# A change to a kernel

A Trainium2 kernel in Tile. Each change is traced through the code before it is run; then its result is given, and at the end why.

## The inputs

From the reference program:

~~~python
D_MODEL = 2048
BATCH = 1
SEQ = 512
DEPTH = 1
D_MIX = D_MODEL
D_RNN = D_MIX // 2
RNN_BLOCKS = 16
RNN_BLOCK = D_RNN // RNN_BLOCKS
CONV_WIDTH = 4
LRU_C = 8.0
MLA_HEADS = 8
QK_NOPE = 128
QK_ROPE = 64
V_HEAD = 128
D_ATT = MLA_HEADS * V_HEAD
Q_LORA = 512
KV_LORA = 512
ROPE_THETA = 10000.0
Q_BLOCK = 128
EPS = 1e-6
IN_SPLITS = (D_RNN, D_RNN, Q_LORA, KV_LORA, QK_ROPE, D_ATT)
D_IN = D_RNN + D_RNN + Q_LORA + KV_LORA + QK_ROPE + D_ATT
ADA_SCALE = 0.5
kernel_name = "hymba_rglru_mla_adaln_layer"
_drawn_inputs = setup_inputs
def setup_inputs(seed: int = 0) -> dict:
    key = jax.random.key(seed)
    ks = jax.random.split(key, 24)
    f32 = jnp.float32
    nrm = lambda k, shape, s: jax.random.normal(k, shape, f32) * s
    gain = lambda k, n: 1.0 + 0.02 * jax.random.normal(k, (DEPTH, n), f32)
    x = jax.random.normal(ks[0], (BATCH, SEQ, D_MODEL), f32)
    c = jax.random.normal(ks[1], (BATCH, D_MODEL), f32)
    offsets = jax.random.randint(ks[2], (BATCH, 1), 0, 1024, dtype=jnp.int32)
    positions = offsets + jnp.arange(SEQ, dtype=jnp.int32)[None, :]
    u = jax.random.uniform(ks[3], (DEPTH, D_RNN), f32, 0.9, 0.999)
    sl = u ** (1.0 / LRU_C)
    lru_lambda = jnp.log(sl) - jnp.log1p(-sl)
    return {
        "x": x,
        "c": c,
        "positions": positions,
        "w_ada": nrm(ks[4], (DEPTH, D_MODEL, 3 * D_MODEL), ADA_SCALE * D_MODEL ** -0.5),
        "b_ada": nrm(ks[5], (DEPTH, 3 * D_MODEL), 0.01),
        "w_in": nrm(ks[6], (DEPTH, D_MODEL, D_IN), D_MODEL ** -0.5),
        "conv_w": nrm(ks[7], (DEPTH, CONV_WIDTH, D_RNN), CONV_WIDTH ** -0.5),
        "conv_b": nrm(ks[8], (DEPTH, D_RNN), 0.01),
        "w_rg_a": nrm(ks[9], (DEPTH, RNN_BLOCKS, RNN_BLOCK, RNN_BLOCK), RNN_BLOCK ** -0.5),
        "b_rg_a": nrm(ks[10], (DEPTH, D_RNN), 0.01),
        "w_rg_x": nrm(ks[11], (DEPTH, RNN_BLOCKS, RNN_BLOCK, RNN_BLOCK), RNN_BLOCK ** -0.5),
        "b_rg_x": nrm(ks[12], (DEPTH, D_RNN), 0.01),
        "lru_lambda": lru_lambda,
        "q_a_norm": gain(ks[13], Q_LORA),
        "w_uq": nrm(ks[14], (DEPTH, Q_LORA, MLA_HEADS * (QK_NOPE + QK_ROPE)), Q_LORA ** -0.5),
        "kv_a_norm": gain(ks[15], KV_LORA),
        "w_ukv": nrm(ks[16], (DEPTH, KV_LORA, MLA_HEADS * (QK_NOPE + V_HEAD)), KV_LORA ** -0.5),
        "q_norm_nope": gain(ks[17], QK_NOPE),
        "q_norm_rope": gain(ks[18], QK_ROPE),
        "k_norm_nope": gain(ks[19], QK_NOPE),
        "k_norm_rope": gain(ks[20], QK_ROPE),
        "w_out": nrm(ks[21], (DEPTH, D_MIX, D_MODEL), D_MIX ** -0.5),
    }
def setup_inputs(seed=0):
    import zlib
    import numpy as np
    out = dict(_drawn_inputs(seed))
    spreads = {}
    factors = {'b_ada': 5.21,
     'conv_b': 8.0,
     'b_rg_a': 200.0,
     'b_rg_x': 64.0,
     'q_a_norm': 8.0,
     'w_uq': 3.6,
     'kv_a_norm': 8.0,
     'q_norm_nope': 8.0,
     'q_norm_rope': 8.0,
     'k_norm_nope': 8.0,
     'k_norm_rope': 8.0}
    for name, (base, spread) in spreads.items():
        noise = np.random.default_rng([zlib.crc32(name.encode()), seed]).standard_normal(out[name].shape)
        drawn = base * np.exp(spread * noise) if base else spread * noise
        out[name] = __import__('jax').numpy.asarray(drawn.astype(out[name].dtype))
    for name, factor in factors.items():
        out[name] = (out[name] * factor).astype(out[name].dtype)
    return out
~~~

## The kernel

This version passes the check below. Parts that the changes do not touch are left out, as marked.

~~~python
import itertools
import math
from contextlib import ExitStack, nullcontext
import numpy as np
import concourse.bass as bass
import concourse.bacc as bacc
import concourse.tile as tile
from concourse import mybir
from concourse.bass_utils import run_bass_kernel_spmd
F32 = mybir.dt.float32
F32R = mybir.dt.float32r
BF16 = mybir.dt.bfloat16
I32 = mybir.dt.int32
AF = mybir.ActivationFunctionType
ALU = mybir.AluOpType
AX = mybir.AxisListType
P = 128
S = 512
D = 2048
NK = D // P
NT = S // P
CHUNKS = ((0, 2), (2, 2), (4, 5), (9, 7))
KRS = ((0, 4), (4, 5), (9, 7))
EPS = 1e-6
MLA_H = 8
WIDE = (3, 2, 2)
NARROW = (6, 3, 3)
NPRE = 1
NPOST = 2
NU = 24
NS = 8
NRB = 8
GROUP = (4, 2, 1, 1)
RSTEPS = {1: 4, 2: 5, 3: 6, 4: 12, 5: 14, 6: 14, 7: 15, 8: 15}
MORDER = tuple(range(8)) + tuple(range(20, 24)) + tuple(range(16, 20)) + tuple(range(8, 16)) + tuple(range(24, 32))
TK = (7, 10, 10, 10, 10)
GSTART = 20
XSTEPS = (36, 40)
P0 = 8
SETUP = (2, 6)
WARM = (6, 0)
SQ_V = (1, 3, 5, 7)
EV_V = (2, 5, 8, 17)
NACC = 6
GRATE = 1.1
BANKS = dict(u=(0, 1, 3), f=(2,), sc=(4, 5), tp=(6,), op=(6,), tq=(7,), oa=(2, 3, 0, 1, 7, 4, 5, 6))
QUOTA = (13, 6, 5, 6, 10)
MAGIC = 12582912.0
C_BADA, C_CW, C_CB, C_BA, C_BX, C_LAM, C_QA, C_KVA, NVEC = 0, 48, 80, 88, 96, 104, 112, 116, 120
R_QN, R_KN, R_QR, R_KR, R_IF, R_ID, R_MK, NROW = 0, 128, 256, 320, 384, 416, 544, 672
TWO_PI = 2.0 * math.pi
def _cut(v, q):
    return round(v / q) * q
P1C = _cut(TWO_PI, 2.0 ** -9)
P2C = _cut(TWO_PI - P1C, 2.0 ** -21)
P3C = TWO_PI - P1C - P2C
def _mod2pi(v):
    return v - round(v / TWO_PI) * TWO_PI
C20, C8 = _mod2pi(2.0 ** 20), _mod2pi(256.0)
C20H, C8H = _cut(C20, 2.0 ** -9), _cut(C8, 2.0 ** -9)
INV_FREQ = np.array([
# ... lines 62 to 70 left out
def body(ctx, nc, tc, a):
    V, G, A, PE, DMA = nc.vector, nc.gpsimd, nc.scalar, nc.tensor, nc.sync
    last_tab = [None]
    def act(out, in_, func, **kw):
        return A.activation(out=out, in_=in_, func=func, **kw)
    def tab(out, in_, func, **kw):
        if last_tab[0] is None:
            i = act(out, in_, func, **kw)
        else:
            with tc.issue_after(last_tab[0]):
                i = act(out, in_, func, **kw)
        last_tab[0] = i.ins if hasattr(i, "ins") else i
        return i
    def stt(out, in0, scalar, in1, op0, op1, **kw):
        return V.scalar_tensor_tensor(out=out, in0=in0, scalar=scalar, in1=in1, op0=op0, op1=op1, **kw)
    mark = [None]
    def behind():
        return tc.issue_after(mark[0]) if mark[0] is not None else nullcontext()
    def ins_of(i):
        return i.ins if hasattr(i, "ins") else i
    def ts(o, i, s1, s2, o0, o1=None):
        if s2 is None:
            return V.tensor_scalar(out=o, in0=i, scalar1=s1, scalar2=None, op0=o0)
        return V.tensor_scalar(out=o, in0=i, scalar1=s1, scalar2=s2, op0=o0, op1=o1)
    def tt(o, x, y, op):
        return V.tensor_tensor(out=o, in0=x, in1=y, op=op)
    def split(hi, lo, src):
        act(hi, src, AF.Copy)
        return tt(lo, src, hi.bitcast(F32), ALU.subtract)
    def mm(out, lhsT, rhs, start, stop, **kw):
        return PE.matmul(out=out, lhsT=lhsT, rhs=rhs, start=start, stop=stop, **kw)
    def mm3(out, wh, wl, xh, xl, start, stop, **kw):
        mm(out, wh, xh, start, False, **kw)
        mm(out, wh, xl, False, False, **kw)
        mm(out, wl, xh, False, stop, **kw)
    def cols(i):
        return slice(i * P, (i + 1) * P)
    def mm_hi(out, wh, c0, xs, start, **kw):
        for i, (xh, xl) in enumerate(xs):
            mm(out, wh[:, cols(c0 + i)], xh, start and i == 0, False, **kw)
            mm(out, wh[:, cols(c0 + i)], xl, False, False, **kw)
    def mm_lo(out, wl, c0, xs, stop, **kw):
        for i, (xh, _) in enumerate(xs):
            last = mm(out, wl[:, cols(c0 + i)], xh, False, stop and i == len(xs) - 1, **kw)
        return last
    def mm3s(out, wh, wl, xs, start, stop):
        mm_hi(out, wh, 0, xs, start)
        mm_lo(out, wl, 0, xs, stop)
    def run(gen):
        for _ in gen:
            pass
    ctx.enter_context(tc.manual_schedule(engines={mybir.EngineType.SP}))
    cst = ctx.enter_context(tc.tile_pool(name="cst", bufs=1))
    pj = ctx.enter_context(tc.tile_pool(name="pj", bufs=1))
    big = ctx.enter_context(tc.tile_pool(name="big", bufs=1))
    psp = ctx.enter_context(tc.tile_pool(name="psp", bufs=1, space=bass.MemoryType.PSUM))
    wctx = ExitStack()
    WT = ("wraw", "whi", "wlo")
    wpool = [[wctx.enter_context(tc.tile_pool(name=t, bufs=1)) for t in WT], 2 * S, WIDE]
    p1ctx = ExitStack()
    p1 = p1ctx.enter_context(tc.tile_pool(name="p1", bufs=1))
    cyc = {}
    def banks(**kinds):
        for kind, lst in kinds.items():
            cyc[kind] = itertools.cycle(lst)
    def bank(kind, name):
        return psp.tile([P, S], F32, tag=f"b{next(cyc[kind])}", name=name)
    banks(mm=(0, 1, 2, 3, 4, 5), aux=(6, 7))
    def pjt(n, dt=F32, name=None):
        return pj.tile([P, S], dt, tag=f"pj{n}", name=name or f"pj{n}")
    def bigt(n, name, dt=F32):
        return big.tile([P, 2, S], dt, tag=f"B{n}", name=name)
    raws = itertools.cycle((None, None, None, 16, 17))
    def wtile(tag, name, dt=F32R):
        pools, n, bufs = wpool
        i = WT.index(tag)
        return pools[i].tile([P, n], dt, tag=tag, name=name, bufs=bufs[i])
    def wraw():
        n = next(raws) if wpool[1] > S and extra_raw[0] else None
        return wtile("wraw", "wraw", F32) if n is None else bigt(n, "wraw").rearrange("p k s -> p (k s)")
    extra_raw = [True]
    wlast = [None]
    def wload(src, n, after=None):
        raw = wraw()
        DMA.dma_start(out=raw[:, :n], in_=src)
        hi, lo = wtile("whi", "whi"), wtile("wlo", "wlo")
        act(hi[:, :n], raw[:, :n], AF.Copy)
        with tc.issue_after(after) if after is not None else nullcontext():
            wlast[0] = ins_of(tt(lo[:, :n], raw[:, :n], hi[:, :n].bitcast(F32), ALU.subtract))
        return hi, lo
    NB = 18
    vec = cst.tile([P, NVEC], F32, name="vec")
    row = cst.tile([P, NROW], F32, name="row")
    pos_i = cst.tile([P, NT], I32, name="pos_i")
    ident = row[:, R_ID:R_ID + P]
    ones = cst.tile([P, P], F32, name="ones")
    mhalf = cst.tile([P, 8], F32, name="mhalf")
    mod = cst.tile([P, 48], F32, name="mod")
    modh = cst.tile([P, 48], F32, name="modh")
    rl = cst.tile([P, 2, 2, NT], F32, name="rl")
    qtab = cst.tile([P, 2, NT, 64], F32, name="qtab")
    ktab = pjt(33, F32, "ktab").rearrange("p (f i c) -> p f i c", f=2, i=NT)
    sp8 = cst.tile([P, 8], F32, name="sp8")
    nsp8 = cst.tile([P, 8], F32, name="nsp8")
    kst_h = cst.tile([P, S], F32R, name="kst_h")
    kst_l = cst.tile([P, S], F32R, name="kst_l")
    ccol = p1.tile([P, NK], F32, name="ccol")
    A.dma_start(out=ccol, in_=a["ccol"])
    c4i = bigt(6, "c4i").rearrange("p k s -> p (k s)")[0:4, :S + 4]
    A.dma_start(out=c4i, in_=a["c4i"])
    c4, id4 = c4i[:, :S], c4i[:, S:]
    V.memset(ones, 1.0)
    V.memset(mhalf, -0.5)
    def rsq(out, ss, scale, n):
        G.tensor_scalar(out=out, in0=ss, scalar1=scale, scalar2=EPS, op0=ALU.mult, op1=ALU.add)
        G.tensor_tensor(out=out, in0=out, in1=mhalf[:, :n], op=ALU.pow)
    cb = p1.tile([P, 4, S], F32, name="cb")
    ch, cl = (pjt(9 + i, F32R, f"c4{n}")[0:4] for i, n in enumerate("hl"))
    sel = pjt(11, F32R, "sel")[0:4].rearrange("p (q o) -> p q o", q=4)
    junk = p1.tile([P, S], BF16, name="junk")
    V.memset(junk, 1.0)
    banks(cps=(0, 1, 2, 3), mr=(4, 5), un=(6, 4, 5, 0, 1, 2, 3), aux=(7,))
    junk_ps = bank("aux", "junk_ps")
    pe_last = [None]
    def chain(f):
        with tc.issue_after(pe_last[0]) if pe_last[0] is not None else nullcontext():
            i = f()
        pe_last[0] = ins_of(i)
        return i
    def warm(n):
        for _ in range(n):
            chain(lambda: mm(junk_ps, junk[:, :P], junk, True, True))
    xt = {}
    xn = [0]
    def xslot(name):
        n = xn[0]
        xn[0] += 1
        return pjt((36, 37, 34, 35)[n % 4], F32, name)
    def xload(k, keep=False):
        xt[k] = pjt(34 + k, F32, f"x{k}") if keep else xslot(f"x{k}")
        DMA.dma_start(out=xt[k], in_=a["x"][k])
    ttr_last = [None]
    def ttr(t, cv, j, first, last):
        with behind():
            ttr_last[0] = V.tensor_tensor_reduce(
                out=t, in0=t, in1=cv, op0=ALU.mult, op1=ALU.add, scale=1.0,
                scalar=vec[:, C_BADA + j:C_BADA + j + 1] if first else modh[:, j:j + 1],
                accum_out=(mod if last else modh)[:, j:j + 1])
    def ada(j, parts=(4,)):
        t = p1.tile([P, 4, S], F32, tag="ada", name="ada", bufs=3)
        n0 = 0
        for w in parts:
            c = slice(n0, n0 + w)
            DMA.dma_start(out=t[:, c], in_=a["ada"][j][:, n0 * S:(n0 + w) * S].rearrange("p (k s) -> p k s", k=w))
            ttr(t[:, c], cb[:, c], j, n0 == 0, n0 + w == 4)
            n0 += w
            yield
    def setup_rope():
        t2 = bigt(NK - 1, "rt")
        rt = [t2[:, i] for i in range(2)]
        tmp = lambda nm: rt["abcde".index(nm) // 4][:, cols("abcde".index(nm) % 4)]
        posf = cst.tile([P, NT], F32, name="posf")
        V.tensor_copy(out=posf, in_=pos_i)
        ang, nn, n2, xx, kk = tmp("a"), tmp("b"), tmp("c"), tmp("d"), tmp("e")
        for i in range(NT):
            ts(ang[:, i * 32:(i + 1) * 32], row[:, R_IF:R_IF + 32], posf[:, i:i + 1], None, ALU.mult)
        def rnd(o, i, s):
            ts(o, i, s, MAGIC, ALU.mult, ALU.add)
            ts(o, o, -MAGIC, None, ALU.add)
        def fma(o, i, s, o2):
            stt(o, i, s, o2, ALU.mult, ALU.add)
# ... lines 242 to 257 left out
        for c in (P1C, P2C, P3C):
            fma(xx, kk, -c, xx)
        ts(xx, xx, 3.1415925, -3.1415925, ALU.min, ALU.max)
        sn, cs = nn, n2
        tab(sn, xx, AF.Sin)
        tab(cs, xx, AF.Sin, scale=0.5)
        tt(cs, cs, cs, ALU.mult)
        ts(cs, cs, -2.0, 1.0, ALU.mult, ALU.add)
        sm = (128 + 64) ** -0.5
        ts(row[:, R_QN:R_QN + P], row[:, R_QN:R_QN + P], sm, None, ALU.mult)
        ts(row[:, R_QR:R_QR + 64], row[:, R_QR:R_QR + 64], sm, None, ALU.mult)
        for t, g0 in ((qtab, R_QR), (ktab, R_KR)):
            for f, sc in enumerate((cs, sn)):
                for hf in range(2):
                    gv = row[:, g0 + 32 * hf:g0 + 32 * hf + 32].rearrange("p (o c) -> p o c", o=1)
                    tt(t[:, f, :, 32 * hf:32 * hf + 32], sc.rearrange("p (i c) -> p i c", i=NT),
                       gv.broadcast_to([P, NT, 32]), ALU.mult)
    def setup_sp():
        lam = vec[:, C_LAM:C_LAM + 8]
        tmp = lambda nm: cst.tile([P, 8], F32, name="sp" + nm)
        ab, s, y, y2, acc, rc = (tmp(x) for x in "abcdef")
        ts(rc, lam, -1.0, None, ALU.mult)
        tt(ab, lam, rc, ALU.max)
        tab(s, ab, AF.Sigmoid, scale=-1.0)
        ts(rc, s, -1.0, 2.0, ALU.mult, ALU.add)
        V.reciprocal(out=rc, in_=rc)
        tt(y, s, rc, ALU.mult)
        tt(y2, y, y, ALU.mult)
        V.memset(acc, 1.0 / 17.0)
        for kx in range(7, -1, -1):
            tt(acc, acc, y2, ALU.mult)
            ts(acc, acc, 1.0 / (2 * kx + 1), None, ALU.add)
        tt(acc, acc, y, ALU.mult)
        ts(rc, lam, -1.0, 0.0, ALU.mult, ALU.max)
        ts(rc, rc, 8.0, None, ALU.mult)
        stt(sp8, acc, 16.0, rc, ALU.mult, ALU.add)
        ts(nsp8, sp8, -1.0, None, ALU.mult)
    ss8 = p1.tile([P, 8], F32, name="ss8")
    sqj, sqv = (bigt(n, "sqj").rearrange("p k s -> p (k s)") for n in (15, 14))
    def xsq(n):
        i, j = n // 2, n % 2
        t = bigt((2, 3, 8, 9, 10, 11, 12, 13)[n], "xtok").rearrange("p k s -> p (k s)")
        DMA.dma_start(out=t, in_=a["xtok"][i][:, j * 1024:(j + 1) * 1024])
        s = ss8[:, j * 4 + i:j * 4 + i + 1]
        if n in SQ_V:
            with behind():
                V.tensor_tensor_reduce(out=sqv, in0=t, in1=t, op0=ALU.mult, op1=ALU.add, scale=1.0, scalar=0.0,
                                       accum_out=s)
        else:
            act(sqj, t, AF.Square, accum_out=s)
    hh, hl = {}, {}
    KT0 = CHUNKS[0][1]
    XR, GR, QC, KVC, GA, KR = 0, 8, 16, 20, 24, 32
    wu = [pjt(24 + i, F32, "wu") for i in range(NU // 4)]
    def wu_load(n):
        DMA.dma_start(out=wu[n], in_=a["winu"][n])
    m0 = [bigt(4 + q, "m0").rearrange("p k s -> p (k s)").rearrange("p (b f) -> p b f", b=8) for q in range(2)]
    for q in range(4):
        DMA.dma_start(out=m0[q // 2][:, 4 * (q % 2):4 * (q % 2) + 4], in_=a["ada0"][:, 4 * q:4 * q + 4])
    xt[0] = pjt(30, F32, "x0")
    DMA.dma_start(out=xt[0], in_=a["x"][0])
    wu_load(0)
    DMA.dma_start(out=vec, in_=a["vec"])
    wu_load(1)
    A.dma_start(out=ident, in_=a["row"][:, R_ID:R_ID + P])
    tab(ccol, ccol, AF.Silu)
    V.tensor_copy(out=sel, in_=id4.rearrange("p (q o) -> p q o", o=1).broadcast_to([4, 4, P]))
    tab(c4, c4, AF.Silu)
    V.tensor_copy(out=ch, in_=c4)
    tt(cl, c4, ch.bitcast(F32), ALU.subtract)
    tab(p1.tile([P, 1], F32, name="sqrt0"), ones[:, 0:1], AF.Sqrt)
    warm(WARM[0])
    mr_ps, m0_ps = bank("mr", "mr_ps"), bank("mr", "m0_ps")
    for b in range(NK):
        if b and b % 4 == 0:
            warm(WARM[1])
        chain(lambda: mm(mr_ps[0:1, 0:P], ccol[:, b:b + 1], m0[b // 8][:, b % 8], b == 0, b == NK - 1))
    mrow = pjt(12, F32, "mrow")[0:1, 0:P]
    V.tensor_copy(out=mrow, in_=mr_ps[0:1, 0:P])
    chain(lambda: mm(m0_ps[:, 0:1], mrow, ones[0:1, 0:1], True, True))
    ts(vec[:, 16:32], vec[:, 16:32], 1.0, None, ALU.add)
    tt(mod[:, 16:17], m0_ps[:, 0:1], vec[:, 16:17], ALU.add)
    xs0 = pjt(31, F32, "xs0")
    mark[0] = ins_of(ts(xs0, xt[0], mod[:, 16:17], None, ALU.mult))
    cps = [bank("cps", "cb_ps") for _ in range(4)]
    def spread(r):
        for q in range(4):
            chain(lambda: mm(cps[q], sel[:, q], r, r is ch, r is cl))
    def proj_raw(n):
        ps = bank("un", "pu")
        chain(lambda: mm(ps, wu[n // 4][:, cols(n % 4)], xs0, True, True))
        with behind():
            if n in EV_V:
                V.tensor_copy(out=slot[MORDER[n]], in_=ps)
            else:
                act(slot[MORDER[n]], ps, AF.Copy)
    slot = {m: pjt(m) for m in MORDER[:NU]}
    spread(ch)
    for n in range(NU - NRB):
        if n % 2 == 0 and n < 14:
            xsq(n // 2)
        if n in (2, 6, 10, 13):
            wu_load({2: 2, 6: 3, 10: 4, 13: 5}[n])
        proj_raw(n)
        if not n:
            spread(cl)
            with behind():
                for q in range(4):
                    if q % 2:
                        V.tensor_copy(out=cb[:, q], in_=cps[q])
                    else:
                        act(cb[:, q], cps[q], AF.Copy)
        if n == 13:
            xsq(7)
    shift0 = ada(0, (3, 1))
    vx, yx, tx, rx = (p1.tile([P, NT], F32, name=n) for n in ("vx", "yx", "tx", "rx"))
    tt(vx, ss8[:, 0:4], ss8[:, 4:8], ALU.add)
    ts(vx, vx, 1.0 / D, EPS, ALU.mult, ALU.add)
    V.reciprocal(out=tx, in_=vx)
    tab(yx, tx, AF.Sqrt)
    tt(tx, yx, yx, ALU.mult)
    stt(tx, tx, -0.5, vx, ALU.mult, ALU.mult)
    stt(rx, tx, 1.5, yx, ALU.add, ALU.mult)
    ix = p1.tile([P, NT], F32, name="ix")
    mark[0] = ins_of(tt(ix, vx, rx, ALU.mult))
    def spread_col(ps, col):
        for i in range(NT):
            chain(lambda: mm(ps[:, cols(i)], col[:, i:i + 1].broadcast_to([P, P]), ident, True, True))
    ib_ps = bank("aux", "ib_ps")
    spread_col(ib_ps, ix)
    run(shift0)
    ib = bigt(7, "ib")[:, 0]
    rb = p1.tile([P, S], F32, name="rb")
    for n in range(NU - NRB, NU):
        proj_raw(n)
    act(ib, ib_ps, AF.Copy)
    KZ = sum(CHUNKS[1])
    def make_h(k):
        if 0 < k < KT0:
            yield from ada(16 + k, (2, 2))
            yield from ada(k, (2, 2))
        x, sc, sh = xt[k], mod[:, 16 + k:17 + k], mod[:, k:k + 1]
        t = bigt(k, f"h{k}", F32R)
        hh[k], hl[k] = t[:, 0], t[:, 1]
        if k < KZ:
            if k:
                act(x, x, AF.Copy, scale=sc)
                stt(x, ib, sh, x, ALU.mult, ALU.add)
            else:
                stt(x, ib_ps, sh, xs0, ALU.mult, ALU.add)
            act(hh[k], x, AF.Copy)
            i = tt(hl[k], x, hh[k].bitcast(F32), ALU.subtract)
            if k < KT0:
                mark[0] = wlast[0] = ins_of(i)
        else:
            stt(x, x, sc, rb, ALU.mult, ALU.mult)
            act(hh[k], x, AF.Identity, bias=sh)
            stt(hl[k], x, sh, hh[k].bitcast(F32), ALU.add, ALU.subtract)
        yield
    rows = [f + k for k in range(KT0, NK) for f in (16, 0)]
    tiles, loaded, summed = [], [0], [0]
    def row_load():
        j = rows[loaded[0]]
        if j >= 16:
            xload(j - 16)
        tiles.append(p1.tile([P, 4, S], F32, tag="ada", name="ada", bufs=3))
        DMA.dma_start(out=tiles[-1], in_=a["ada"][j].rearrange("p (k s) -> p k s", k=4))
        loaded[0] += 1
    def row_sums(n, tie=None):
        while summed[0] < n:
            row_load()
            mark[0] = wlast[0] if tie is None else tie
            j = rows[summed[0]]
            ttr(tiles.pop(0), cb, j, True, True)
            summed[0] += 1
            if j < 16:
                run(make_h(j))
    NCH = len(CHUNKS)
    slot.update({m: pjt(m) for m in range(33) if m not in slot})
    def evac(ci, m, ps):
        if ci == 0:
            act(slot[m], ps, AF.Copy)
        else:
            tt(slot[m], ps, slot[m], ALU.add)
    def hs(ci):
        k0, kc = CHUNKS[ci]
        return [(hh[k], hl[k]) for k in range(k0, k0 + kc)]
    def kept(ci, m, p):
        if ci == 2:
            tt(p, slot[m], rb, ALU.mult)
        elif ci:
            act(p, slot[m], AF.Copy)
    def store(ci, m, p):
        n = MORDER.index(m)
        if ci == 2 and n < NU:
            act(slot[m], p, AF.Identity, bias=b0[:, n:n + 1])
        else:
            act(slot[m], p, AF.Copy)
    def proj_group(ci, ms, src, ks):
        kc = len(ks)
        xs = [(hh[k], hl[k]) for k in ks]
        ps = [bank("mm", "pp") for _ in ms]
        for m, p in zip(ms, ps):
            kept(ci, m, p)
        kw = dict(skip_group_check=ci > 0)
        wh, wl = wload(src, len(ms) * kc * P)
        for i, p in enumerate(ps):
            mm_hi(p, wh, i * kc, xs, not ci, **kw)
        for i, m in enumerate(ms):
            mm_lo(ps[i], wl, i * kc, xs, True, **kw)
            store(ci, m, ps[i])
    def proj_stream(ci, ms, src, ks, ahead):
        ps = [bank("mm", "pp") for _ in ms]
        for m, p in zip(ms, ps):
            kept(ci, m, p)
        kw = dict(skip_group_check=ci > 0)
        tail = [None]
        for j, k in enumerate(ks):
            tie = wlast[0]
            if not ci:
                ahead(k)
            x, end = [(hh[k], hl[k])], j == len(ks) - 1
            for n in range(len(ms) // 4):
                wh, wl = wload(src[j, n], 4 * P, None if k else mark[0])
                q = range(4 * n, 4 * n + 4)
                for i in q:
                    with tc.issue_after(tail[0]) if end and tail[0] is not None else nullcontext():
                        mm_hi(ps[i], wh, i % 4, x, not ci and j == 0, **kw)
                    if end:
                        tail[0] = ins_of(mm_lo(ps[i], wl, i % 4, x, True, **kw))
                        store(ci, ms[i], ps[i])
                if not end:
                    for i in q:
                        mm_lo(ps[i], wl, i % 4, x, False, **kw)
            if ci:
                ahead(k, tie)
    def proj_last(n, kind, parts):
        ps = bank(kind, "pp")
        kc = CHUNKS[LC][1]
        for k0, k1 in parts:
            wh, wl = wload(a[f"win{LC}"][n, :, k0 * P:k1 * P], (k1 - k0) * P)
            mm3s(ps, wh, wl, hs(LC)[k0:k1], k0 == 0, k1 == kc)
            if k1 == kc:
                evac(LC, MORDER[n], ps)
            yield
    def proj_kr(ci):
        k0, kc = KRS[ci]
        xs = [(hh[k], hl[k]) for k in range(k0, k0 + kc)]
        ps = bank("mm", "pk")
        raw = wraw()
        DMA.dma_start(out=raw[:, :kc * 64], in_=a[f"wkr{ci}"])
        hl_ = wtile("whi", "wkhl")
        w3 = hl_[:, :kc * P].rearrange("p (k h c) -> p k h c", k=kc, h=2)
        r3 = raw[:, :kc * 64].rearrange("p (k c) -> p k c", k=kc)
        act(w3[:, :, 0], r3, AF.Copy)
        tt(w3[:, :, 1], r3, w3[:, :, 0].bitcast(F32), ALU.subtract)
        if ci == 1:
            tt(slot[KR], slot[KR], rb, ALU.mult)
        for i, (h, l) in enumerate(xs):
            mm(ps, hl_[:, cols(i)], h, i == 0, False)
            mm(ps, hl_[:, cols(i)], l, False, i == kc - 1)
        evac(ci, KR, ps)
    NCH = len(CHUNKS)
    LC = NCH - 1
    def first_ahead(k):
        if k:
            xload(k)
            run(make_h(k))
    run(make_h(0))
    rb_ps, sh_ps = bank("un", "rb_ps"), bank("un", "sh_ps")
    spread_col(rb_ps, rx)
    act(rb, rb_ps, AF.Copy)
    chain(lambda: mm(sh_ps[:, 0:P], mod[:, 0:1].broadcast_to([P, P]), ident, True, True))
    shrow = p1.tile([P, P], F32, name="shrow")
    act(shrow, sh_ps[:, 0:P], AF.Copy)
    banks(mm=(0, 1, 2, 3, 4, 5, 6, 7))
    proj_stream(0, MORDER[NU:NU + NS], a["wins0"], (0, 1), first_ahead)
    row_sums(1)
    b0 = p1.tile([P, NU], F32, name="b0")
    row_sums(2)
    def bias0():
        for n0 in range(0, NU, 8):
            n1 = min(NU, n0 + 8)
            t = bigt(13 + n0 // 8, "w0t").rearrange("p k s -> p (k s)")
            DMA.dma_start(out=t[:, :(n1 - n0) * P], in_=a["w0t"][:, n0 * P:n1 * P])
            with behind():
                for n in range(n0, n1):
                    c = cols(n - n0)
                    V.tensor_tensor_reduce(out=t[:, c], in0=t[:, c], in1=shrow, op0=ALU.mult, op1=ALU.add,
                                           scale=1.0, scalar=0.0, accum_out=b0[:, n:n + 1])
            yield
    def ahead(k, tie):
        row_sums(RSTEPS[k], tie)
        if k >= 5:
            next(bias, None)
    bias = bias0()
    ks = tuple(range(1, sum(CHUNKS[1])))
    proj_stream(1, MORDER[:NS], a["wins1"], ks, ahead)
    steps = [(MORDER[NS + 2 * g:NS + 2 * g + 2], a["win1a"][g], ks) for g in range((NU - NS) // 2)]
    steps += [(MORDER[NU + 2 * g:NU + 2 * g + 2], a["win1"][g], ks[1:]) for g in range((32 - NU) // 2)]
    n0, n1 = summed[0], 12
    for g, st in enumerate(steps):
        proj_group(1, *st)
        row_sums(n0 + (n1 - n0) * (g + 1) // len(steps))
        if g == len(steps) // 2:
            proj_kr(0)
    DMA.dma_start(out=row[:, :R_ID], in_=a["row"][:, :R_ID])
    DMA.dma_start(out=row[:, R_MK:], in_=a["row"][:, R_MK:])
    DMA.dma_start(out=pos_i, in_=a["pos"])
    ks = tuple(range(CHUNKS[2][0], sum(CHUNKS[2])))
    proj_stream(2, MORDER[:NS], a["wins2"], ks, ahead)
    n0, n1 = summed[0], 2 * (NK - KT0)
    for g in range(32 - NS):
        if g == 12:
            proj_kr(1)
        if g == SETUP[0]:
            with tc.issue_after(wlast[0]):
                setup_sp()
        if g == SETUP[1]:
            with tc.issue_after(wlast[0]):
                setup_rope()
        proj_group(2, MORDER[NS + g:NS + g + 1], a["win2"][g], ks)
        if g < 31 - NS:
            row_sums(n0 + (n1 - n0) * (g + 1) // (31 - NS))
    p1ctx.close()
    extra_raw[0] = False
    rgctx = ExitStack()
    rg = rgctx.enter_context(tc.tile_pool(name="rg", bufs=1))
    LK0 = CHUNKS[-1][0]
    FREE = list(range(LK0)) + list(range(16, NB))
    kvt = [bigt(FREE[i], f"kvt{i}", F32R) for i in range(5)]
    XC = [FREE[5 + i] for i in range(4)]
    AL = [FREE[9 + i] for i in range(2)]
    xcn, aln = [0], [0]
    def half(tags, cnt, cache, name):
        n = cnt[0]
        cnt[0] += 1
        if n % 2 == 0:
            cache[0] = bigt(tags[(n // 2) % len(tags)], name)
        return cache[0][:, n % 2]
    xcc, alc = [None], [None]
    def tmp(name):
        return rg.tile([P, S], F32, tag="t", name=name, bufs=4)
    def rg_conv(m):
        w = lambda t: vec[:, C_CW + 8 * t + m:C_CW + 8 * t + m + 1]
        x = slot[XR + m]
        xc = half(XC, xcn, xcc, "xc")
        act(xc, x, AF.Identity, scale=w(3), bias=vec[:, C_CB + m:C_CB + m + 1])
        for s in (1, 2, 3):
            stt(xc[:, s:S], x[:, 0:S - s], w(3 - s), xc[:, s:S], ALU.mult, ALU.add)
        xs = rg.tile([P, 2, S], F32R, tag="xs", name="xs", bufs=2)
        xh, xl = xs[:, 0], xs[:, 1]
        split(xh, xl, xc)
        raw = rg.tile([P, 256], F32, tag="graw", name="graw", bufs=2)
        DMA.dma_start(out=raw, in_=a["wrg"][m])
        gh = rg.tile([P, 256], F32R, tag="gh", name="gh", bufs=2)
        gl = rg.tile([P, 256], F32R, tag="gl", name="gl", bufs=2)
        split(gh, gl, raw)
        pr = bank("aux", "pr")
        mm3(pr, gh[:, 0:P], gl[:, 0:P], xh, xl, True, True)
        pi = bank("aux", "pi")
        mm3(pi, gh[:, P:2 * P], gl[:, P:2 * P], xh, xl, True, True)
        tab(x, pr, AF.Sigmoid, bias=vec[:, C_BA + m:C_BA + m + 1])
        ig = tmp("ig")
# ... lines 622 to 624 left out
    def rg_decay(m):
        r = slot[XR + m]
        al = half(AL, aln, alc, "al")
        tab(al, r, AF.Exp, scale=nsp8[:, m:m + 1])
        tab(r, r, AF.Tanh, scale=sp8[:, m:m + 1])
        a2 = tmp("a2")
        act(a2, al, AF.Square)
        stt(r, a2, 1.0, r, ALU.add, ALU.mult)
        return al
    def rg_scan(m, xc, al):
        r = slot[XR + m]
        tt(xc, r, xc, ALU.mult)
        V.tensor_tensor_scan(out=r, data0=al, data1=xc, initial=0.0, op0=ALU.mult, op1=ALU.add)
    def lat_stat(sq0, j, src):
        if j == 0:
            act(sq0, src, AF.Square)
            return
        sq = tmp("lsq")
        act(sq, src, AF.Square)
        tt(sq0, sq0, sq, ALU.add)
        if j == 3:
            ps = bank("aux", "lps")
            for i in range(NT):
                mm(ps[:, i:i + 1], sq0[:, i * P:(i + 1) * P], ones[:, 0:1], True, True)
            return ps
    def lat_fin(ps, which):
        ss = cst.tile([P, NT], F32, name=f"ls{which}")
        V.tensor_copy(out=ss, in_=ps[:, 0:NT])
        rsq(rl[:, which, 0, :], ss, 1.0 / 512.0, NT)
        tt(rl[:, which, 1, :], rl[:, which, 0, :], rl[:, which, 0, :], ALU.mult)
    def lat_split(hi, lo, src, gcol):
        act(hi, src, AF.Copy, scale=vec[:, gcol:gcol + 1])
        stt(lo, src, vec[:, gcol:gcol + 1], hi.bitcast(F32), ALU.mult, ALU.subtract)
# ... lines 658 to 662 left out
    def latent(m, base, which, hi, lo, gcol, cache=[None]):
        j = m - base
        if j == 0:
            cache[0] = rg.tile([P, S], F32, tag="lacc", name="lacc")
        lps = lat_stat(cache[0], j, slot[m])
        if j:
            hi[j] = pjt(m - 1, F32R, f"lat{m}")
        lat_split(hi[j], lo[j], slot[m], gcol + j)
        if j == 3:
            lat_fin(lps, which)
    def do_kr():
# ... lines 674 to 684 left out
        sk = cst.tile([P, NT], F32, name="sk")
        V.tensor_reduce(out=sk, in_=q3, axis=AX.X, op=ALU.add)
# ... lines 687 to 689 left out
        A_ = ab[:, 0:256].rearrange("p (i c) -> p i c", i=NT)
        B_ = ab[:, 256:512].rearrange("p (i c) -> p i c", i=NT)
# ... lines 692 to 704 left out
    def fin_gr(m):
        yt = tmp("yt")
        tt(yt, slot[XR + m], slot[GR + m], ALU.mult)
        yh[m] = pjt(XR + m, F32R, f"yh{m}")
        yl[m] = pjt(GR + m, F32R, f"yl{m}")
        split(yh[m], yl[m], yt)
    banks(mm=(0, 1, 2, 3), aux=(4, 5, 6, 7))
# ... lines 712 to 749 left out
    wpool[:] = [[ctx.enter_context(tc.tile_pool(name=t + "n", bufs=1)) for t in WT], S, NARROW]
    p3ctx = ExitStack()
    p3 = p3ctx.enter_context(tc.tile_pool(name="p3", bufs=1))
    mask = p3.tile([P, S], F32, name="mask")
    V.memset(mask[:, :S - P], 0.0)
    act(mask[:, S - P:], row[:, R_MK:], AF.Copy)
    HT = FREE[5:]
    banks(**BANKS)
    KT, QT = HT[0:3], HT[3:6]
    grp = {}
    def produce(g):
# ... lines 761 to 763 left out
        qp = [p3.tile([P, S], F32R, tag=f"qp{(2 * g + d) % 3}", name="qp") for d in range(2)]
# ... lines 765 to 796 left out
        def nope(pb, u, which, grow, dst):
            kt = p3.tile([P, S], F32, tag="kt", name="kt", bufs=2)
            s = p3.tile([P, 4], F32, tag="hs", name="hs", bufs=2)
            for i in range(2):
                act(kt[:, i * 256:(i + 1) * 256], pb[i][:, 0:256], AF.Copy)
            for q in range(4):
                jk = p3.tile([P, P], BF16, tag="jk", name="jk")
# ... lines 804 to 823 left out
        def val(pb, u):
            for i in range(2):
                for d in range(2):
                    c0 = 256 + d * P
                    act(vt4[d][:, 2 * u + i], pb[i][:, c0:c0 + P], AF.Copy, scale=rl[:, 0, 0, 2 * u + i:2 * u + i + 1])
            yield
        def qrope(pb, u):
            if u == 0:
                qs.append(p3.tile([P, S], F32, tag="qs", name="qs"))
            for i in range(2):
                act(qs[0][:, cols(2 * u + i)], pb[i][:, 256:384], AF.Copy)
            yield
        qs = []
        def qpe():
            o = p3.tile([P, S], F32, tag="qb", name="qo")
            act(o, qs[0], AF.Square)
            s = p3.tile([P, 8], F32, tag="hs8", name="hs8")
# ... lines 841 to 849 left out
            B_ = p3.tile([P, S], F32, tag="qa", name="qB")
# ... lines 851 to 861 left out
            H = (slice(0, 64), slice(64, P))
# ... lines 863 to 866 left out
        def qfin(pb, u):
            fs = [qrope(pb, u), nope(pb, u, 1, R_QN, qT)]
            return fs + [qpe()] if u else fs
        yield from unit("wq", 384, qh, ql, qfin)
        yield from unit("wkv", 512, kvh, kvl, lambda pb, u: [nope(pb, u, 0, R_KN, kT), val(pb, u)])
    def attend(g):
        kT, qT, qp, vt4 = grp[g]
        for hd in range(2):
            h = 2 * g + hd
            PT = p3.tile([P, NT, S], F32, tag="PT", name="PT")
            def block(i):
# ... lines 878 to 885 left out
                nm = p3.tile([P, 1], F32, tag="nm", name="nm", bufs=4)
                sm = p3.tile([P, 1], F32, tag="sm", name="sm", bufs=4)
                V.tensor_tensor_reduce(out=sp[:, :n], in0=sp[:, :n], in1=mask[:, S - n:], op0=ALU.add, op1=ALU.min,
                                       scale=-1.0, scalar=3e38, accum_out=nm)
                pr = p3.tile([P, S], F32, tag="pr", name="pr", bufs=2)
# ... lines 891 to 900 left out
            def pv():
# ... lines 902 to 905 left out
                yt = p3.tile([P, S], F32, tag="yt", name="yt")
# ... lines 907 to 922 left out
    YS = [QC + 3, KVC + 3, KR, 33, 34, KVC, KVC + 1, KVC + 2]
    ops = {}
    HV = [slice(0, S // 2), slice(S // 2, S)]
# ... lines 926 to 933 left out
        wh, wl = wload(a["wout"][m][:, k0 * P:k1 * P], (k1 - k0) * P)
# ... lines 935 to 944 left out
    AT = list(range(LK0, 16))
    def load_c():
        for i in range(2):
            t = bigt(AT[5 + i], f"cbo{i}")
            DMA.dma_start(out=t, in_=a["c"][2 * i:2 * i + 2].rearrange("(o k) s -> o k s", o=1).broadcast_to([P, 2, S]))
            cb2.append(t)
# ... lines 951 to 953 left out
    ring.append(lambda: p3.tile([P, 2, S], F32, tag="ada3", name="ada"))
    gq, loaded, gated = [], [0], [0]
    def gload():
        j, hf = 32 + order[loaded[0] // 2], loaded[0] % 2
        t = ring[loaded[0] % len(ring)]()
        A.dma_start(out=t, in_=a["ada"][j][:, hf * 1024:(hf + 1) * 1024].rearrange("p (k s) -> p k s", k=2))
        gq.append(t)
        loaded[0] += 1
    def gate():
        j, hf = 32 + order[gated[0] // 2], gated[0] % 2
        ttr(gq.pop(0), cb2[hf], j, hf == 0, hf == 1)
        gated[0] += 1
    def gates(n):
        ready, freed = len(gq), gated[0]
        while loaded[0] < min(32, freed + len(ring)):
            gload()
        while ready and gated[0] < n:
            with tc.issue_after(wlast[0]):
                gate()
            ready -= 1
    XRT = FREE[0:5] + [KT[0], KT[1], QT[0]]
    xo, nload = {}, [0]
    def oload():
        n = nload[0]
        mp = order[2 * n] // 2
        nload[0] += 1
        xo[mp] = bigt(XRT[n], "xo")
        for d in range(2):
            DMA.dma_start(out=xo[mp][:, d], in_=a["x"][2 * mp + d])
    def paced():
        st = 0
        for n, _ in enumerate(fillers()):
            if n >= GSTART:
                gates(int(st * GRATE))
                st += 1
            if n in XSTEPS:
                oload()
            yield
# ... lines 992 to 1035 left out
    def advance():
        for g_ in list(pipe):
            try:
                next(g_)
            except StopIteration:
                pipe.remove(g_)
    fill = paced()
    done = [0]
    def ticks(prod, att, n, quota):
# ... lines 1045 to 1052 left out
        for s in range(n):
# ... lines 1054 to 1060 left out
            while done[0] < f0 + quota * (s + 1) // n:
                next(fill, None)
                done[0] += 1
    ticks(produce(0), None, TK[0], QUOTA[0])
    for g in range(4):
        ticks(produce(g + 1) if g < 3 else None, attend(g), TK[g + 1], QUOTA[g + 1])
    while pipe:
        advance()
        next(fill, None)
    run(fill)
    def ofin(m, ps):
        r = xo[m // 2][:, m % 2]
        for i, t in enumerate(HV if m == order[-1] else [slice(0, S)]):
            stt(r[:, t], (ps if m != order[-1] else ops[m, i])[:, t], mod[:, 32 + m:33 + m], r[:, t], ALU.mult, ALU.add)
            A.dma_start(out=a["out"][m][:, t], in_=r[:, t])
    for m in order[4 + NPRE:4 + NPRE + NPOST]:
        oproj(m, 8, 12, True, False)
        half.add(m)
    wh, wl = wload(a["wlast"], 4 * P)
    for n, m in enumerate(order):
        if n < 4:
            mm3(ops[m], wh[:, cols(n)], wl[:, cols(n)], yh[15], yl[15], False, True)
        ks = [] if n < 4 else [(15, 16)] if m in half3 else [(12, 16)] if m in half else [(8, 12), (12, 16)]
        if m not in acc and m not in half:
            ks = [(0, 4), (4, 8)] + ks
        while gated[0] < 2 * n + 2:
            gates(32)
        for k0, k1 in ks:
            gates(min(32, gated[0] + 1))
            oproj(m, k0, k1, k0 == 0 or (m in acc and k0 == 8), k1 == 16)
        if nload[0] < min(8, n // 2 + 2):
            oload()
# ... lines 1093 to 1098 left out
def _layout(x, c, positions, w_ada, b_ada, w_in, conv_w, conv_b, w_rg_a, b_rg_a, w_rg_x, b_rg_x, lru_lambda,
# ... lines 1100 to 1102 left out
    d = {}
    d["x"] = con(x[0].T).reshape(NK, P, S)
    d["xtok"] = con(x[0]).reshape(NT, P, D)
    d["c"] = con(c).reshape(4, S)
    d["c4i"] = np.concatenate([d["c"], np.eye(4, dtype=f)], axis=1)
    d["ccol"] = con(c.reshape(NK, P).T)
    d["ada0"] = con(w_ada[0].reshape(NK, P, 3, D)[:, :, 1, :P].transpose(1, 0, 2))
    d["pos"] = con(positions[0].reshape(NT, P).T)
    d["ada"] = con(w_ada[0].T).reshape(48, P, D)
    w = w_in[0]
    cols = np.concatenate([w[:, 0:2048], w[:, 2048:2560], w[:, 2560:3072], w[:, 3136:4160]], axis=1)
    c4 = cols.reshape(NK, P, 32, P)
    c4 = c4[:, :, list(MORDER)]
    def groups(k0, k1, n0, n1, G):
        t = c4[k0:k1, :, n0:n1].reshape(k1 - k0, P, (n1 - n0) // G, G, P)
        return con(t.transpose(2, 1, 3, 0, 4)).reshape((n1 - n0) // G, P, G * (k1 - k0) * P)
    def pieces(k0, k1, n0, n1):
        return con(c4[k0:k1, :, n0:n1].reshape(k1 - k0, P, (n1 - n0) // 4, 4 * P).transpose(0, 2, 1, 3))
    d["winu"] = pieces(0, 1, 0, NU)[0]
    d["w0t"] = con(c4[0, :, :NU].transpose(2, 1, 0)).reshape(P, NU * P)
    d["wins0"] = pieces(0, 2, NU, NU + NS)
    kn = sum(CHUNKS[1])
    d["wins1"] = pieces(1, kn, 0, NS)
    d["win1a"] = groups(1, kn, NS, NU, 2)
    d["win1"] = groups(2, kn, NU, 32, 2)
    k0, k1 = CHUNKS[2][0], sum(CHUNKS[2])
    d["wins2"] = pieces(k0, k1, 0, NS)
    d["win2"] = groups(k0, k1, NS, 32, 1)
    d["win3"] = groups(CHUNKS[3][0], NK, 0, 32, 1)
    kr4 = w[:, 3072:3136].reshape(NK, P, 64)
    for ci, (k0, kc) in enumerate(KRS):
        d[f"wkr{ci}"] = con(kr4[k0:k0 + kc].transpose(1, 0, 2)).reshape(P, kc * 64)
    g = np.zeros((8, P, 2, P), f)
    for m in range(8):
        for gi, wr in enumerate((w_rg_a[0], w_rg_x[0])):
            for b in range(2):
                g[m, b * 64:(b + 1) * 64, gi, b * 64:(b + 1) * 64] = wr[2 * m + b]
    d["wrg"] = g.reshape(8, P, 256)
    kv = w_ukv[0].reshape(4, P, 4, 2, 2, P)
    d["wkv"] = con(kv.transpose(2, 1, 0, 4, 3, 5)).reshape(4, P, 2048)
    uq = w_uq[0].reshape(4, P, 4, 2, 192).transpose(2, 1, 0, 3, 4)
    parts = [uq[..., 0:128].reshape(4, P, 4, 256), uq[..., 128:192].reshape(4, P, 4, 128)]
    d["wq"] = con(np.concatenate(parts, axis=-1)).reshape(4, P, 1536)
    d["wlast"] = con(w_out[0][15 * P:, NACC * P:(NACC + 4) * P])
    d["wout"] = con(w_out[0].reshape(16, P, 16, P).transpose(2, 1, 0, 3)).reshape(16, P, 2048)
    v = np.zeros((P, NVEC), f)
    v[:, 0:48] = b_ada[0].reshape(48, P).T
    v[:, C_CW:C_CW + 32] = conv_w[0].reshape(4, 8, P).transpose(2, 0, 1).reshape(P, 32)
    for col, arr in ((C_CB, conv_b), (C_BA, b_rg_a), (C_BX, b_rg_x), (C_LAM, lru_lambda)):
        v[:, col:col + 8] = arr[0].reshape(8, P).T
    for col, arr in ((C_QA, q_a_norm), (C_KVA, kv_a_norm)):
        v[:, col:col + 4] = arr[0].reshape(4, P).T
    d["vec"] = v
    r = np.zeros((P, NROW), f)
    for col, arr in ((R_QN, q_norm_nope), (R_KN, k_norm_nope), (R_QR, q_norm_rope), (R_KR, k_norm_rope)):
        r[:, col:col + arr.shape[1]] = arr[0][None, :]
    r[:, R_IF:R_IF + 32] = INV_FREQ[None, :]
    r[:, R_ID:R_ID + P] = np.eye(P, dtype=f)
    r[:, R_MK:R_MK + P] = np.triu(np.full((P, P), -1e30, f), 1)
    d["row"] = r
    return d
def kernel(**inputs):
    arrays = _layout(**{k: np.asarray(v) for k, v in inputs.items()})
    nc = bacc.Bacc("TRN2", target_bir_lowering=False, num_devices=1, dynamic_dma_scratch_size=1024)
    a = {k: nc.dram_tensor("in_" + k, v.shape, mybir.dt.from_np(v.dtype), kind="ExternalInput").ap()
         for k, v in arrays.items()}
    a["out"] = nc.dram_tensor("out", (16, P, S), F32, kind="ExternalOutput").ap()
    with tile.TileContext(nc, schedule_with_timeline_sim=True) as tc:
        with ExitStack() as ctx:
            body(ctx, nc, tc, a)
    r = run_bass_kernel_spmd(nc, [{"in_" + k: v for k, v in arrays.items()}], core_ids=[0])
    o = np.asarray(r.results[0]["out"]).reshape(D, S)
    return np.ascontiguousarray(o.T).reshape(1, S, D)
~~~

## The check

Each version is built for the chip and then run in the instruction-level simulator with its race detector on. The run must end, and the outputs must be finite and agree with the reference within bounds. A version can fail by a data race, a semaphore race, a deadlock, NaN or inf, wrong values, a read of memory that it has not written, or a refusal by the build. The simulator fills memory that was never written with NaN and refuses most reads of bytes that still belong to an earlier tile. Tile gives a tile its slot at its first write; tiles of one tag take their slots in the order in which the code first writes them, while other ready work may be reordered; a deadlock over slots is found when the kernel is built. The race detector takes semaphore waits and drains, with what follows from them, as order. Queue order serves between TensorE's matmuls and transposes, except in the row-tile case below; on another engine it does not order a compute instruction's write after an earlier compute instruction's read, whatever the distance. It also counts as data races, when nothing orders them, two engines on one PSUM bank and 32-partition quadrant, reads included; two matmuls from different row tiles of one tiling mode into one bank and quadrant; and two Pool instructions in which different Q7 cores both read or both write the same 16 partitions, the cores being counted from each operand's start partition. A wait on an engine's compute instruction covers its earlier compute instructions. Most reads of SBUF or PSUM bytes last written under another tensor's name are refused, padding included.

## Change 1, to the kernel above

~~~diff
--- before.py
+++ after.py
@@ -28,8 +28,10 @@
 NPRE = 1
 NPOST = 2
 NU = 24
+NF = 8
+PLAN = {0: "cqq", 1: "sq", 2: "wq", 4: "q", 6: "q", 8: "wq", 10: "q"}
 NS = 8
-NRB = 8
+NRB = 6
 GROUP = (4, 2, 1, 1)
 RSTEPS = {1: 4, 2: 5, 3: 6, 4: 12, 5: 14, 6: 14, 7: 15, 8: 15}
 MORDER = tuple(range(8)) + tuple(range(20, 24)) + tuple(range(16, 20)) + tuple(range(8, 16)) + tuple(range(24, 32))
@@ -38,7 +40,7 @@
 XSTEPS = (36, 40)
 P0 = 8
 SETUP = (2, 6)
-WARM = (6, 0)
+WARM = (8, 2)
 SQ_V = (1, 3, 5, 7)
 EV_V = (2, 5, 8, 17)
 NACC = 6
@@ -178,6 +180,7 @@
     A.dma_start(out=ccol, in_=a["ccol"])
     c4i = bigt(6, "c4i").rearrange("p k s -> p (k s)")[0:4, :S + 4]
     A.dma_start(out=c4i, in_=a["c4i"])
+    A.dma_start(out=vec, in_=a["vec"])
     c4, id4 = c4i[:, :S], c4i[:, S:]
     V.memset(ones, 1.0)
     V.memset(mhalf, -0.5)
@@ -308,67 +311,83 @@
     hh, hl = {}, {}
     KT0 = CHUNKS[0][1]
     XR, GR, QC, KVC, GA, KR = 0, 8, 16, 20, 24, 32
-    wu = [pjt(24 + i, F32, "wu") for i in range(NU // 4)]
+    wu = [pjt(24 + i, F32, "wu") for i in range(NF // 4)]
     def wu_load(n):
         DMA.dma_start(out=wu[n], in_=a["winu"][n])
-    m0 = [bigt(4 + q, "m0").rearrange("p k s -> p (k s)").rearrange("p (b f) -> p b f", b=8) for q in range(2)]
-    for q in range(4):
-        DMA.dma_start(out=m0[q // 2][:, 4 * (q % 2):4 * (q % 2) + 4], in_=a["ada0"][:, 4 * q:4 * q + 4])
+    m0 = p1.tile([P, 4, S], F32, tag="ada", name="m0", bufs=3).rearrange("p k s -> p (k s)")
+    m0 = m0.rearrange("p (b f) -> p b f", b=NK)
+    for q in range(2):
+        DMA.dma_start(out=m0[:, 8 * q:8 * q + 8], in_=a["ada0"][:, 8 * q:8 * q + 8])
     xt[0] = pjt(30, F32, "x0")
     DMA.dma_start(out=xt[0], in_=a["x"][0])
-    wu_load(0)
-    DMA.dma_start(out=vec, in_=a["vec"])
-    wu_load(1)
-    A.dma_start(out=ident, in_=a["row"][:, R_ID:R_ID + P])
+    for n in range(NF // 4):
+        wu_load(n)
     tab(ccol, ccol, AF.Silu)
     V.tensor_copy(out=sel, in_=id4.rearrange("p (q o) -> p q o", o=1).broadcast_to([4, 4, P]))
     tab(c4, c4, AF.Silu)
     V.tensor_copy(out=ch, in_=c4)
     tt(cl, c4, ch.bitcast(F32), ALU.subtract)
     tab(p1.tile([P, 1], F32, name="sqrt0"), ones[:, 0:1], AF.Sqrt)
+    ts(vec[:, 16:32], vec[:, 16:32], 1.0, None, ALU.add)
+    x0b = pjt(28, F32, "x0b")
+    act(x0b, xt[0], AF.Copy, scale=vec[:, 16:17])
     warm(WARM[0])
     mr_ps, m0_ps = bank("mr", "mr_ps"), bank("mr", "m0_ps")
+    cps = [bank("cps", "cb_ps") for _ in range(4)]
+    def spread(r, qs=range(4)):
+        for q in qs:
+            chain(lambda: mm(cps[q], sel[:, q], r, r is ch, r is cl))
     for b in range(NK):
-        if b and b % 4 == 0:
-            warm(WARM[1])
-        chain(lambda: mm(mr_ps[0:1, 0:P], ccol[:, b:b + 1], m0[b // 8][:, b % 8], b == 0, b == NK - 1))
+        if b == NK // 2:
+            spread(ch)
+        chain(lambda: mm(mr_ps[0:1, 0:P], ccol[:, b:b + 1], m0[:, b], b == 0, b == NK - 1))
     mrow = pjt(12, F32, "mrow")[0:1, 0:P]
     V.tensor_copy(out=mrow, in_=mr_ps[0:1, 0:P])
+    spread(cl, range(2))
     chain(lambda: mm(m0_ps[:, 0:1], mrow, ones[0:1, 0:1], True, True))
-    ts(vec[:, 16:32], vec[:, 16:32], 1.0, None, ALU.add)
-    tt(mod[:, 16:17], m0_ps[:, 0:1], vec[:, 16:17], ALU.add)
+    spread(cl, range(2, 4))
+    warm(WARM[1])
     xs0 = pjt(31, F32, "xs0")
-    mark[0] = ins_of(ts(xs0, xt[0], mod[:, 16:17], None, ALU.mult))
-    cps = [bank("cps", "cb_ps") for _ in range(4)]
-    def spread(r):
-        for q in range(4):
-            chain(lambda: mm(cps[q], sel[:, q], r, r is ch, r is cl))
+    mark[0] = ins_of(stt(xs0, xt[0], m0_ps[:, 0:1], x0b, ALU.mult, ALU.add))
+    xs0h, xs0l = pjt(26, F32R, "xs0h"), pjt(27, F32R, "xs0l")
+    slot = {m: pjt(m) for m in MORDER[:NU]}
+    wuw = []
+    def wuw_load(n):
+        wuw.append(wload(a["winv"][n], 8 * P))
     def proj_raw(n):
         ps = bank("un", "pu")
-        chain(lambda: mm(ps, wu[n // 4][:, cols(n % 4)], xs0, True, True))
+        if n < NF:
+            chain(lambda: mm(ps, wu[n // 4][:, cols(n % 4)], xs0, True, True))
+        else:
+            wh, wl = wuw[(n - NF) // 8]
+            c = cols((n - NF) % 8)
+            chain(lambda: mm(ps, wh[:, c], xs0h, True, False))
+            chain(lambda: mm(ps, wh[:, c], xs0l, False, False))
+            chain(lambda: mm(ps, wl[:, c], xs0h, False, True))
         with behind():
             if n in EV_V:
                 V.tensor_copy(out=slot[MORDER[n]], in_=ps)
             else:
                 act(slot[MORDER[n]], ps, AF.Copy)
-    slot = {m: pjt(m) for m in MORDER[:NU]}
-    spread(ch)
+    xsteps = iter(range(8))
     for n in range(NU - NRB):
-        if n % 2 == 0 and n < 14:
-            xsq(n // 2)
-        if n in (2, 6, 10, 13):
-            wu_load({2: 2, 6: 3, 10: 4, 13: 5}[n])
+        for what in PLAN.get(n, ()):
+            if what == "q":
+                xsq(next(xsteps))
+            elif what == "w":
+                wuw_load(len(wuw))
+            elif what == "c":
+                with behind():
+                    for q in range(4):
+                        if q % 2:
+                            V.tensor_copy(out=cb[:, q], in_=cps[q])
+                        else:
+                            act(cb[:, q], cps[q], AF.Copy)
+            else:
+                with behind():
+                    split(xs0h, xs0l, xs0)
         proj_raw(n)
-        if not n:
-            spread(cl)
-            with behind():
-                for q in range(4):
-                    if q % 2:
-                        V.tensor_copy(out=cb[:, q], in_=cps[q])
-                    else:
-                        act(cb[:, q], cps[q], AF.Copy)
-        if n == 13:
-            xsq(7)
+    DMA.dma_start(out=ident, in_=a["row"][:, R_ID:R_ID + P])
     shift0 = ada(0, (3, 1))
     vx, yx, tx, rx = (p1.tile([P, NT], F32, name=n) for n in ("vx", "yx", "tx", "rx"))
     tt(vx, ss8[:, 0:4], ss8[:, 4:8], ALU.add)
@@ -524,9 +543,7 @@
             xload(k)
             run(make_h(k))
     run(make_h(0))
-    rb_ps, sh_ps = bank("un", "rb_ps"), bank("un", "sh_ps")
-    spread_col(rb_ps, rx)
-    act(rb, rb_ps, AF.Copy)
+    sh_ps = bank("un", "sh_ps")
     chain(lambda: mm(sh_ps[:, 0:P], mod[:, 0:1].broadcast_to([P, P]), ident, True, True))
     shrow = p1.tile([P, P], F32, name="shrow")
     act(shrow, sh_ps[:, 0:P], AF.Copy)
@@ -557,6 +574,9 @@
     steps += [(MORDER[NU + 2 * g:NU + 2 * g + 2], a["win1"][g], ks[1:]) for g in range((32 - NU) // 2)]
     n0, n1 = summed[0], 12
     for g, st in enumerate(steps):
+        if g == 1:
+            with tc.issue_after(wlast[0]):
+                V.reciprocal(out=rb, in_=ib)
         proj_group(1, *st)
         row_sums(n0 + (n1 - n0) * (g + 1) // len(steps))
         if g == len(steps) // 2:
@@ -1118,7 +1138,8 @@
         return con(t.transpose(2, 1, 3, 0, 4)).reshape((n1 - n0) // G, P, G * (k1 - k0) * P)
     def pieces(k0, k1, n0, n1):
         return con(c4[k0:k1, :, n0:n1].reshape(k1 - k0, P, (n1 - n0) // 4, 4 * P).transpose(0, 2, 1, 3))
-    d["winu"] = pieces(0, 1, 0, NU)[0]
+    d["winu"] = pieces(0, 1, 0, NF)[0]
+    d["winv"] = pieces(0, 1, NF, NU)[0].reshape(2, -1, P, 4 * P).transpose(0, 2, 1, 3).reshape(2, P, -1)
     d["w0t"] = con(c4[0, :, :NU].transpose(2, 1, 0)).reshape(P, NU * P)
     d["wins0"] = pieces(0, 2, NU, NU + NS)
     kn = sum(CHUNKS[1])
~~~

### Trace

1. The hunks in order.
 - Constants: `NF = 8`, `PLAN`, `NRB` 8 to 6, `WARM` (6,0) to (8,2).
 - `vec` is loaded on the Activation queue, right after `c4i`.
 - `wu` shrinks to pj24 and pj25. `m0` moves from big tags B4 and B5 to one `ada` slot.
 - `ident` moves to the SP queue after the first `proj_raw` loop.
 - New pj tiles: `x0b` (28), `xs0h` (26), `xs0l` (27). `xs0` is formed from PSUM `m0_ps`, and `mod[:, 16:17]` loses its writer.
 - `spread` (banks 0-3) is interleaved with the `mr_ps` group (bank 4).
 - `proj_raw` for n >= 8 uses split weights from `wload(a["winv"][n], 8 * P)`.
 - `rb_ps` and its copy into `rb` are removed. `V.reciprocal(out=rb, in_=ib)` is added at g == 1 of the `steps` loop.
 - `_layout`: `winu` is shortened and `winv` is new.

2. PLAN counts. There are two q at n=0 and one at each of 1, 2, 4, 6, 8 and 10, so eight, which matches `iter(range(8))`. The w entries sit at 2 and 8. The loop covers n=0..17. n=8..15 reads `wuw[0]`, loaded at n=2, and n=16..23 reads `wuw[1]`, loaded at n=8. The split `s` at n=1 precedes n=8. The indices close.

3. Layout. `pieces(0,1,8,24)[0]` is (4,128,512). It reshapes to (2,2,128,512), transposes to (2,128,2,512) and flattens to (2,128,1024). Column block (n-8)%8 of entry (n-8)//8 is therefore MORDER entry n. `winu` is (2,128,512), read for n//4 in {0,1}. Both agree with their readers.

4. m0. The tile holds 4*512 = 2048 columns, viewed as 16 blocks of 128, and two DMAs fill blocks 0-7 and 8-15. `ada` has three slots, and m0's last reader is the b=15 matmul, so a later `ada` tile can take the slot. Closed by `m0[:, b]` being its only read.

5. Is there a PSUM fault in the interleaving? The Trainium skill's PSUM page says that a start matmul clears bits only in its own 2 KiB bank. The `mr_ps` group is in bank 4, `cps` in banks 0-3, `m0_ps` in bank 5 and junk in bank 7. No group shares a bank with another open group. Each `cps[q]` gets ch (start) and then cl (stop), in chain order. Bank 0 is next used by `pu` at n=3, after the `c` copies of n=0. This closes.

6. xs0. `stt(xs0, xt[0], m0_ps[:, 0:1], x0b, ...)` has two SBUF tensors, both starting at partition 0, and a PSUM pointer scalar. The PSUM page does not count pointer scalars against the one-PSUM-tensor limit. The value is x0*m0 + x0*(1+b), the same as before. `x0b` follows the `ts` on `vec[:, 16:32]`, whose load is now earlier. Legal and correct.

7. Does anything read the now unwritten `mod[:, 16:17]`? `make_h(0)` forms the slice `sc`, but its k=0 branch uses `xs0` and not `sc`. The printed readers for k>0 use columns 17 and up. Closed by `stt(x, ib_ps, sh, xs0, ALU.mult, ALU.add)`.

8. Slots of the split tiles. `whi` and `wlo` have two buffers each, and `wuw` holds both. The third `wload`, in `proj_stream(0)`, needs the slot whose last reader is n=15, earlier in the PE chain, so there is no cycle. The pj26 and pj27 tiles are last read at n=23, while slots 26 and 27 are written in the `store` of `proj_stream(0)`. The raws cycle only shifts by two positions.

9. ident. Its DMA precedes `spread_col(ib_ps, ix)` and the `sh_ps` matmul in code order. `sel` comes from `id4`, not `ident`. Closed.

10. rb. The old writer `act(rb, rb_ps, AF.Copy)` stood right after `run(make_h(0))`. The only printed writer left is the reciprocal at g == 1 of `steps`. The value is sound: ib = vx*rx is the root of vx, and its reciprocal is rx. The question is whether any reader comes earlier. Readers are `make_h(k)` for k >= KZ, `kept` with ci == 2, and `proj_kr(1)`.

11. KZ = sum(CHUNKS[1]) = 2+2 = 4, so `make_h(4)` takes the else branch: `stt(x, x, sc, rb, ALU.mult, ALU.mult)`. It is run when its shift row is summed. `rows` begins 18, 2, 19, 3, 20, 4, 21, 5.
 - `row_sums(1)` and `row_sums(2)` do rows 18 and 2, and run make_h(2).
 - `proj_stream(1, ...)` has ks = (1,2,3). `if ci: ahead(k, tie)` runs at the end of every trip.
 - k=1: RSTEPS 4, rows 19 and 3, make_h(3), which uses `ib`.
 - k=2: RSTEPS 5, row 20.
 - k=3: RSTEPS 6, row 4. With j=4 < 16, `run(make_h(j))` runs make_h(4).
 All of this comes before `steps` is built.

12. Is that order firm? `summed[0]` is 6 on entry to `steps`, so n0 = 6, and g=0 calls row_sums(6+6*1//12) = row_sums(6), which does nothing. The reciprocal is traced only at g == 1, after the read in make_h(4). Dependencies follow the traced order, so the reciprocal is a write after that read and cannot supply it. `rb` is a fresh `p1` tile with no other printed writer, and the left-out ranges lie outside this stretch.

13. Consequence. The VectorE instruction for h4 reads 512 columns of `rb` that nothing has written under that name. The storage is NaN-filled or another tile's; at best Tile cannot even place the tile before a write. Either way the first fault is the unwritten read, ahead of any NaN carried to h4 and the outputs.

14. For completeness, `ib` in B7 must outlive the reciprocal. h7 is made at row index 11, at the end of `steps`, after g == 1. That part is sound, as are the ci == 2 readers of `rb`.

15. Weighing. The front-end rearrangement traces clean. The moved computation of `rb` comes one `make_h` too late, since h4 needs it during `proj_stream(1)`. This holds on every schedule. The forecast is a read of never-written memory; a build refusal of the unwritten tile, or NaN seen downstream, is less likely to be what is reported.

Verdict before the run: it reads memory that it has not written, or goes out of bounds (chance of passing: 4 in 100).

### Result

The version read memory that it had not written, or went out of bounds.

~~~text
RuntimeError: Attempt to read data for sbuf tensor rb_343 (id: 85) accessed memory that's uninitialized
~~~

## Trying a fix

Steps 10 to 13 found this fault: `rb_343` in the message is the `rb` tile, and the uninitialized read is the one by `make_h(4)` in step 11. The reciprocal must be traced after `ib` is complete and before `proj_stream(1, ...)`; the line before `bias = bias0()` suits both.

~~~diff
--- before.py
+++ after.py
@@ -568,4 +568,6 @@
         if k >= 5:
             next(bias, None)
+    with tc.issue_after(wlast[0]):
+        V.reciprocal(out=rb, in_=ib)
     bias = bias0()
     ks = tuple(range(1, sum(CHUNKS[1])))
@@ -575,7 +577,4 @@
     n0, n1 = summed[0], 12
     for g, st in enumerate(steps):
-        if g == 1:
-            with tc.issue_after(wlast[0]):
-                V.reciprocal(out=rb, in_=ib)
         proj_group(1, *st)
         row_sums(n0 + (n1 - n0) * (g + 1) // len(steps))
~~~

`ib` is copied from PSUM before `make_h(0)`, and its B7 storage is not reused until `make_h(7)`, so the moved reciprocal reads whole data and writes all 512 columns of `rb` before every printed reader. `issue_after` names an earlier VectorE instruction that does not wait for the reciprocal, so the edge closes no cycle. No tile or bank is added. The remaining risk is a race or value fault in the rearranged front end that the aborted run had not yet reported. Chance of passing: 88 in 100.

The patched version passed the check.

The run confirms that `rb` is now written in time and that the rearranged front end passes; a chip has not run it. The patch cures the fault and gives up only the reciprocal's later place. "must be traced" "before `proj_stream(1, ...)`" is too strict: any place after `ib` is complete and before `make_h(4)`, even in the first two calls of `ahead`, would write it in time. No other printed line needs mending.

## Why change 1 failed

The deciding rule, no read of a tile before its first write, comes from the check's text. Before the change, `act(rb, rb_ps, AF.Copy)` stood ahead of `proj_stream(1, ...)` and protected this read. The message names no instruction, but in the printed code the read for h4 is the only read of `rb` traced ahead of the reciprocal. By the code a chip would be harmed (not run): h4 would be scaled by whatever bytes the slot held.

The trace in hindsight. The forecast was right, and steps 11 and 12 decided it. Step 7's "The printed readers for k>0 use columns 17 and up" is false, since `sh = mod[:, k:k+1]` also reads columns 1 to 15 of `mod`. Column 16 still has no reader beyond the formed slice, so that step's conclusion stands.

The result settles step 13's doubt: the build went through and the simulator refused the read. The patched version keeps the rest of the rearranged front end, so the conclusions of steps 2 to 9 led to no fault in the simulator.

To carry over. When a change moves the sole write of a shared tile later, list every reader with the trip that runs it, including readers run through helpers such as `row_sums`, and check that the first of them still comes after the write.
